# A change to a kernel

A Trainium2 kernel in raw Bass. Each change is traced through the code before it is run; then its result is given, and at the end why.

## The inputs

From the reference program:

~~~python
D_MODEL = 1024
BATCH = 1
SEQ = 256
DEPTH = 2
GRID_W = 64
CTX_LEN = 256
N_MIXERS = 2
N_RET_LAYERS = (DEPTH + 1) // 2
N_DIFF_LAYERS = DEPTH // 2
RET_HEADS = 4
RET_DK = D_MODEL // RET_HEADS
RET_DV = 2 * RET_DK
RET_CHUNK = 128
RET_IN = 2 * RET_HEADS * RET_DK + 3 * RET_HEADS * RET_DV
DIFF_HEADS = 8
DIFF_D = D_MODEL // (2 * DIFF_HEADS)
DIFF_Q_BLOCK = 128
FFN_HIDDEN = ((8 * D_MODEL // 3 + 127) // 128) * 128
CONV_W = 3
ROPE_BASE = 10000.0
EPS = 1e-6
DEPTH_2 = 1
HEAD_DIM = 64
N_HEADS_A = 8
N_HEADS_B = 8
D_A = N_HEADS_A * HEAD_DIM
D_B = N_HEADS_B * HEAD_DIM
N_IDX_HEADS = 8
IDX_DIM = 64
D_RNN = 512
N_RNN_BLOCKS = 8
RNN_BLOCK = D_RNN // N_RNN_BLOCKS
CONV_WIDTH = 4
LRU_C = 8.0
D_FF = 4 * D_MODEL
MOBA_BLOCK = 256
MOBA_TOPK = 3
DSA_MAX_TOPK = 256
Q_BLOCK = 128
N_BUCKETS = 32
MAX_DISTANCE = 128
N_BRANCHES = 3
N_ATTN_HEADS = N_HEADS_A + N_HEADS_B
NEG = -1e30
D_IN = sum(IN_SPLITS)
IN_OFFSETS = tuple(int(o) for o in np.cumsum(IN_SPLITS)[:-1])
def setup_inputs(seed=0):
    out = dict(first_inputs(seed))
    for name, value in second_inputs(seed + 1).items():
        if name != "x":
            out[name + "_2"] = value
    return out
def setup_inputs(seed=0):
    import zlib
    import numpy as np
    out = dict(_drawn_inputs(seed))
    spreads = {}
    factors = {'diff_lq1': 2.963,
     'diff_lk1': 4.29,
     'diff_lq2': 2.922,
     'diff_lk2': 3.953,
     'ffn_conv_b': 5.168,
     'b_r_2': 8.0,
     'b_i_2': 4.522}
    for name, (base, spread) in spreads.items():
        noise = np.random.default_rng([zlib.crc32(name.encode()), seed]).standard_normal(out[name].shape)
        drawn = base * np.exp(spread * noise) if base else spread * noise
        out[name] = __import__('jax').numpy.asarray(drawn.astype(out[name].dtype))
    for name, factor in factors.items():
        out[name] = (out[name] * factor).astype(out[name].dtype)
    return out
~~~

## The kernel

This version passes the check below. Parts that the changes do not touch are left out, as marked.

~~~python
import math
from contextlib import ExitStack
import numpy as np
import concourse.bass as bass
from concourse import mybir
ALU = mybir.AluOpType
ACT = mybir.ActivationFunctionType
AX = mybir.AxisListType
F32 = mybir.dt.float32
F32R = mybir.dt.float32r
BF16 = mybir.dt.bfloat16
P = 128
D = 1024
KD = D // P
SEQ, CTX = 256, 256
TOK = SEQ + CTX
EPS = 1e-6
NEG = -1e30
RH, RDK, RDV = 4, 256, 512
# ... lines 20 to 28 left out
UNIT = 1024
SLOTS = 4
# ... lines 31 to 39 left out
def rope_tables(width):
    half = width // 2
    inv = (10000.0 ** (-np.arange(0, half, 2, dtype=np.float32) / np.float32(half))).astype(np.float32)
    t = np.arange(SEQ)
    cos, sin = np.zeros((SEQ, width), np.float32), np.zeros((SEQ, width), np.float32)
    for n, pos in enumerate((t // GRID_W, t % GRID_W)):
        ang = pos.astype(np.float32)[:, None] * inv[None, :]
        c, s = np.cos(ang), np.sin(ang)
        cos[:, n * half:(n + 1) * half] = np.concatenate([c, c], 1)
        sin[:, n * half:(n + 1) * half] = np.concatenate([-s, s], 1)
    return cos, sin
def shape_constants():
    p = np.arange(P)[:, None].astype(np.float32)
    u = np.arange(512)[None, :].astype(np.float32)
    fwd, bwd = u - p, 384 + p - u
    dist = np.stack([np.maximum(fwd, 0), np.maximum(bwd, 0)], 1)
    mask = np.stack([(fwd >= 0)[:, 0:128], (bwd >= 0)[:, 384:512]], 1).astype(np.float32)
# ... lines 57 to 62 stand in the diff
    n = np.maximum(dist2, 0)
    exact = BUCKETS // 2
    nf = np.maximum(n, 1).astype(np.float32)
    large = exact + (np.log(nf / np.float32(exact)) / np.float32(math.log(MAX_DIST / exact))
                     * np.float32(BUCKETS - exact)).astype(np.int32)
    bucket = np.where(n < exact, n, np.minimum(large, BUCKETS - 1))
    hot = np.zeros((BUCKETS + 1, 384), np.float32)
    hot[bucket, np.arange(384)] = 1.0
    hot[:, dist2 < 0] = 0.0
    hot[BUCKETS, dist2 < 0] = 1.0
    pick = np.zeros((P, 4), np.float32)
# ... lines 74 to 76 left out
    rows8 = np.zeros((P, 8), np.float32)
    select = np.zeros((P, 2, 32), np.float32)
    for c in range(2):
        select[:, c, c] = 1.0
        for q in range(4):
            rows8[32 * q + c, 4 * c + q] = 1.0
    return {
# ... lines 84 to 90 stand in the diff
    }
FWD_BLOCKS = [(0, 0, 256, 0), (1, 128, 128, 0), (2, 0, 256, 256), (3, 0, 256, 128), (2, 256, 256, 0), (3, 384, 128, 0)]
BWD_BLOCKS = [(0, 0, 128, 384), (1, 0, 256, 256), (2, 0, 256, 128), (3, 0, 256, 0), (2, 256, 128, 384), (3, 256, 256, 256)]
# ... lines 94 to 102 left out
GATES = [q for q, (_, n) in enumerate(MODS) if n % 3 == 2]
# ... lines 104 to 110 left out
    def mark(self, ins, sem):
        ins.then_inc(sem, 1)
        self.n[sem.name] = self.n.get(sem.name, 0) + 1
        self.last = sem
    def settle(self):
        if self.last is not None:
            self.eng.wait_ge(self.last, self.value(self.last))
# ... lines 118 to 127 left out
        self.base, self.i, self.per, self.start = 0, None, 0, 0
    def now(self):
        return self.base if self.i is None else self.base + self.i * self.per
    def next(self):
        v = self.now()
        self.base += 1
        return v
# ... lines 135 to 140 left out
def ds(i, n):
    return slice(i, i + n) if isinstance(i, int) else bass.ds(i, n)
def build(nc, a, out):
    ctx = ExitStack()
    with ctx:
        def sb(name, shape, dt=F32):
            return ctx.enter_context(nc.sbuf_tensor(name, shape, dt))
        def sem(name):
            return ctx.enter_context(nc.semaphore(name))
# ... lines 150 to 152 left out
        wh = sb("wh", [P, SLOTS, UNIT], F32R)
        wl = sb("wl", [P, SLOTS, UNIT], F32R)
        uh = sb("uh", [P, KD, TOK], F32R)
        ul = sb("ul", [P, KD, TOK], F32R)
        ah = sb("ah", [P, SLOTS, TOK], F32R)
        al = sb("al", [P, SLOTS, TOK], F32R)
        c32 = sb("cvec", [P, KD, 32])
# ... lines 160 to 162 left out
        ident = sb("ident", [P, P])
# ... lines 164 to 183 left out
        ps = ctx.enter_context(nc.psum_tensor("ps", [P, 8, 512], F32))
        def area(kb, *shape):
            n = int(np.prod(shape))
            o = int(kb * 256)
            assert o + n <= ARENA, (kb, shape)
            v = arena[:, o:o + n]
            if len(shape) == 1:
                return v
            names = "abcd"[:len(shape)]
            return v.rearrange(f"p ({' '.join(names)}) -> p {' '.join(names)}",
                               **dict(zip(names[1:], shape[1:])))
        yt = area(0, 16, TOK)
        qk = area(32, 4, 512)
        pf, pb = area(32, 1280), area(37, 1280)
# ... lines 198 to 204 stand in the diff
        vres = res[:, 0:2, :].rearrange("p a (b c) -> p (a b) c", b=2)
        sgf = res[:, 2:4, :].rearrange("p a (b c) -> p (a b) c", b=2)
        kdist = kret[:, 0:1024].rearrange("p (a b) -> p a b", a=2)
        kmask = kret[:, 1024:1280].rearrange("p (a b) -> p a b", a=2)
        kcos = kret[:, 1280:1792].rearrange("p (a b) -> p a b", a=2)
        ksin = kret[:, 1792:2304].rearrange("p (a b) -> p a b", a=2)
# ... lines 211 to 216 left out
        rows_a, xt = [area(8 + 4 * t, D) for t in range(4)], area(24, KD, TOK)
        first = [area(kb, UNIT) for kb in (0, 4, 40, 44, 54, 58, 71, 75)]
        norm_b = (area(60, KD, SEQ), [area(kb, D) for kb in (32, 36, 0, 4)])
# ... lines 220 to 224 left out
        hid = area(0, FT, TOK)
        hid2 = area(0, FT, SEQ)
        hid3 = area(0, MT, SEQ)
        lin = area(60, 2, 2, TOK)
# ... lines 229 to 232 left out
        dkt = area(14, 2, TOK)
        dvs = [area(18, 4, 256), area(40, 4, 256)]
        dpr = area(22, 2, 4, TOK)
# ... lines 236 to 263 left out
        def conv_col(n, k):
            return fcol[:, ds(k + 16, 1)] if n == TOK else fcol2[:, ds(k, 1)]
# ... lines 266 to 268 left out
        main, side = 0, 4
# ... lines 270 to 291 left out
        xt_act, xt_vec = sem("xt_act"), sem("xt_vec")
        rows_in = (sem("x_in"), sem("ctx_in"))
        hi_done = sem("hi_done")
        lo_done = sem("lo_done")
        ak_hi, ak_lo = sem("ak_hi"), sem("ak_lo")
        unit_used = sem("unit_used")
        turned = sem("turned")
        act_evac = sem("act_evac")
        emptied = sem("emptied")
        act_own = sem("act_own")
        vec_own = sem("vec_own")
# ... lines 303 to 310 left out
        ada_turned, ada_taken = sem("ada_turned"), sem("ada_taken")
        row_rms, xn_ready = sem("row_rms"), sem("xn_ready")
# ... lines 313 to 319 stand in the diff
        y_turned, yt_act, yt_vec = sem("y_turned"), sem("yt_act"), sem("yt_vec")
        ada_summed, ada_added, mods_kept = sem("ada_summed"), sem("ada_added"), sem("mods_kept")
# ... lines 322 to 336 left out
        qk_rot = sem("qk_rot")
# ... lines 338 to 377 left out
        def _(sp):
            S = Count()
            def load(parts):
                s = S.next()
                for j in range(SLOTS):
                    sp.wait_ge(lo_done, s * SLOTS + (j - SLOTS + 1))
# ... lines 384 to 490 left out
        def _(pe):
            S, G, A = Count(), Count(), Count()
# ... lines 493 to 498 left out
            def three(o, lh, ll, rh, rl, first, last):
                pe.matmul(o, lh, rh, start=first, stop=False)
                pe.matmul(o, lh, rl, start=False, stop=False)
                return pe.matmul(o, ll, rh, start=False, stop=last)
            def units(fresh=False):
                s = S.next()
                for j in range(SLOTS):
                    pe.wait_ge(lo_done, s * SLOTS + (j + 1))
# ... lines 507 to 509 left out
            def step_tokens(tiles, n=512, skip=lambda t: 0, fresh=False):
                hb = open_group()
                for j in units(fresh):
# ... lines 513 to 519 left out
                    mm.then_inc(unit_used, 1)
            def step_features(n, fresh=False):
                hb = open_group()
                for j in units(fresh):
# ... lines 524 to 529 left out
                    mm.then_inc(unit_used, 1)
# ... lines 531 to 543 left out
            def step_down(bank0, tiles, first, last, late=True, kt=None, half=False, src=None, finish=False, apart=False):
# ... lines 545 to 548 left out
                for p, some in enumerate(passes):
# ... lines 550 to 552 left out
                    for j in range(SLOTS):
                        if p == 0:
                            pe.wait_ge(lo_done, s * SLOTS + (j + 1))
# ... lines 556 to 566 left out
                        if p == len(passes) - 1:
                            mm.then_inc(unit_used, 1)
                        elif j == SLOTS - 1:
                            mm.then_inc(rows_done, 1)
            def finish_apart(bank0, tiles):
                for c in range(2):
                    for j in range(SLOTS):
                        for t in tiles:
                            mm = three(ps[:, bank0(t) + c, :], ah[:, j, t * P:(t + 1) * P], al[:, j, t * P:(t + 1) * P],
                                       wh[:, j, c * 512:c * 512 + 512], wl[:, j, c * 512:c * 512 + 512], False, j == SLOTS - 1)
                        if c:
                            mm.then_inc(unit_used, 1)
                        elif j == SLOTS - 1:
                            mm.then_inc(half_done, 1)
            def turn_rows(batch, n, loads):
                pe.wait_ge(rows_loaded[batch], 16 * loads)
                begin_row()
                pe.transpose(ps[:, side, 0:n], rows[0:n, batch, :], ident[0:n, 0:n]).then_inc(turned, 1)
            row_groups = Count()
            def begin_row():
                G.next()
# ... lines 588 to 590 left out
            def turn_normed(ahead, first, second):
                halves = [open_group()]
                turned_norms[0] += 1
                def turn(half, t, f):
                    return pe.transpose(turned_tile(halves[half], f, t * P, (t + 1) * P), xn[:, t, f * P:(f + 1) * P], ident[:, :])
                n = 3 * turned_norms[0] - 2
                keep_clock(ps[:, halves[0] + 3, 384:TOK], ahead)
# ... lines 598 to 600 left out
                keep_clock(ps[:, halves[0] + 3, 384:TOK], first)
                halves.append(open_group())
                for f in range(4, KD):
                    turn(1, 0, f)
                keep_clock(ps[:, halves[0] + 3, 384:TOK], second)
                for f in range(KD):
# ... lines 607 to 611 left out
            def keep_clock(o, n):
                for _ in range(n):
                    pe.matmul(o, ident[:, :], ident[:, :], start=True, stop=True)
            def all_emptied():
                pe.wait_ge(emptied, G.now())
            pe.wait_ge(ident_loaded, 16)
            def turn_part(tile0, xns, hb):
                for t in range(2):
                    pe.wait_ge(xn_ready, tile0 + t + 1)
                    for f in range(KD):
                        mm = pe.transpose(normed_out(hb, f)[:, t * P:(t + 1) * P], xns[t][:, f * P:(f + 1) * P], ident[:, :])
# ... lines 623 to 635 left out
                turn_ada(n, side + 1)
            def turn_table():
                pe.wait_ge(hot_loaded, 32)
# ... lines 639 to 657 stand in the diff
            keep_clock(ps[:, side + 3, 384:TOK], 8)
            for u in range(2):
                first_ada(0, u)
            turn_part(0, rows_a[0:2], main)
            turn_rows(2, 96, 2)
            keep_clock(ps[:, side + 2, 384:TOK], 4)
# ... lines 664 to 668 left out
            pe.wait_ge(xt_vec, 1)
            turn_part(2, rows_a[2:4], main)
            keep_clock(ps[:, side + 2, 384:TOK], 4)
# ... lines 672 to 682 left out
            def dense_tokens(half):
                G.next()
                base = S.next() * SLOTS
                for j in range(SLOTS):
                    pe.wait_ge(lo_done, base + j + 1)
                    for k in range(2):
                        f = 2 * j + k
                        for t in range(4):
                            mm = three(ps[:, half + t, :], uh[:, f, t * P:(t + 1) * P], ul[:, f, t * P:(t + 1) * P],
# ... lines 692 to 697 stand in the diff
                    for x in range(4):
                        mm = pe.matmul(ps[32 * x:32 * x + 32, half + 3, 0:256], select[:, c, :], sums[q][:, c, x * 256:(x + 1) * 256],
                                       start=c == 0, stop=c == 1)
# ... lines 701 to 706 left out
            def turn_gate(q, half):
                pe.wait_ge(ada_taken, 5 + q)
                pe.transpose(ps[0:16, half + 3, 256:256 + P], gate_cols, ident[:, :]).then_inc(gate_turned, 1)
# ... lines 710 to 717 left out
                        turn_gate(q, half)
            def mods_emptied(q):
# ... lines 720 to 731 stand in the diff
                    n = 256 if k < 2 else 512
                    for f in range(2):
                        mm = pe.matmul(o, qkt[:, 2 + f, k * P:(k + 1) * P], qkt[:, f, 0:n], start=f == 0, stop=f == 1)
                mm.then_inc(scored, 1)
            def attend(v0, reads, tiles, half):
                for t in tiles:
                    for n, (c, k) in enumerate(reads[t]):
# ... lines 739 to 741 left out
            def attend_split(h, z, reads, tiles, half):
                pe.wait_ge(v_low, h + 1)
                pe.wait_ge(p_low, 2 * h + z + 1)
                for t in tiles:
                    for n, (c, k) in enumerate(reads[t]):
# ... lines 747 to 750 left out
                        mm = three(ps[:, half + t % 2, :], ph, (pfl, pbl)[z][:, c:c + P], ah[:, k, :], al[:, k, :],
                                   n == 0, n == len(reads[t]) - 1)
                mm.then_inc(attended, 1)
            def turn_y(pair, half):
                for f in range(4):
                    for t in range(2):
                        c = (f % 2) * SEQ + t * P
                        mm = pe.transpose(ps[:, half + f // 2, c:c + P], sgf[:, 2 * pair + t, f * P:(f + 1) * P], ident[:, :])
                mm.then_inc(y_turned, 1)
# ... lines 760 to 775 stand in the diff
                        elif j == 1:
                            pe.wait_ge(gated, 4 * h - 1)
# ... lines 778 to 780 left out
                if h:
                    y_taken(2 * h - 1)
# ... lines 783 to 786 left out
                for j in dense_tokens(side):
                    if j == 0:
# ... lines 789 to 806 stand in the diff
                        score_tiles((0, 1, 2), side)
                    elif j == 1:
# ... lines 809 to 811 left out
                for j in dense_tokens(side):
# ... lines 813 to 826 left out
            def project_rows(half, part):
                for s in range(RH):
                    x = A.next()
                    base = S.next() * SLOTS
                    for j in range(SLOTS):
                        pe.wait_ge(lo_done, base + j + 1)
                        pe.wait_ge(ak_lo, x * SLOTS + j + 1)
                        for t in range(2):
                            o = part * SEQ + t * P
                            for c in range(2):
                                mm = three(ps[:, half + 2 * t + c, :], ah[:, j, o:o + P], al[:, j, o:o + P],
                                           wh[:, j, c * 512:(c + 1) * 512], wl[:, j, c * 512:(c + 1) * 512],
                                           s == 0 and j == 0, s == RH - 1 and j == SLOTS - 1)
                        mm.then_inc(unit_used, 1)
                        yield s, j
            mods_emptied(6)
            pe.wait_ge(gated, 4 * RH - 2)
            last = G.now()
            G.next()
            for s, j in project_rows(main, 0):
# ... lines 847 to 855 left out
                elif (s, j) == (1, 2):
                    y_taken(2 * RH - 1)
                    turn_y(1, side)
            G.next()
            y_taken(2 * RH)
# ... lines 861 to 864 left out
            def dense_features(half, passes=((0, TOK),), fresh=0):
                g = G.next()
# ... lines 867 to 869 left out
                for x, (c, n) in enumerate(passes):
                    for j in range(SLOTS):
                        pe.wait_ge(lo_done, base + j + 1)
                        if fresh:
                            pe.wait_ge(part_low, SLOTS * (fresh + x - 1) + j + 1)
# ... lines 875 to 880 left out
                        if x == len(passes) - 1:
                            mm.then_inc(unit_used, 1)
                        yield SLOTS * x + j
            first_up = G.now()
            pe.wait_ge(part_low, 3 * SLOTS)
            for i in range(11):
# ... lines 887 to 893 left out
                if i == 1:
                    pe.wait_ge(part_low, 4 * SLOTS)
# ... lines 896 to 925 left out
            def project_parts(x_half, c_half):
                bank0 = lambda t: (x_half, c_half)[t // 2] + 2 * (t % 2)
                x, base = A.next(), S.next() * SLOTS
                for tiles in ((0, 1), (2, 3)):
                    open_group()
                    for j in range(SLOTS):
                        pe.wait_ge(lo_done, base + j + 1)
# ... lines 933 to 937 left out
                        if tiles[0]:
                            mm.then_inc(unit_used, 1)
# ... lines 940 to 947 left out
                for tiles in ((0, 1), (2, 3)):
                    for j in range(SLOTS):
                        pe.wait_ge(lo_done, base + j + 1)
# ... lines 951 to 955 left out
                        if tiles[0]:
                            mm.then_inc(unit_used, 1)
# ... lines 958 to 966 left out
            def turn_qk(i):
                pe.wait_ge(qk_rot, RH + i + 1)
# ... lines 969 to 1015 left out
            def project_qk(i):
# ... lines 1017 to 1021 left out
                else:
                    pe.wait_ge(emptied, g - 2)
                    pe.wait_ge(part_low, 5 * SLOTS)
                base = S.next() * SLOTS
                passes = ((0, 1, 2, 3),) if i else ((0, 1), (2, 3))
                for x, tiles in enumerate(passes):
                    for j in range(SLOTS):
                        pe.wait_ge(lo_done, base + j + 1)
                        if x:
                            pe.wait_ge(part_low, 5 * SLOTS + j + 1)
# ... lines 1032 to 1038 left out
                        if x == len(passes) - 1:
                            mm.then_inc(unit_used, 1)
                        yield SLOTS * x + j
            def project_v(i):
# ... lines 1043 to 1047 left out
                for j in units():
# ... lines 1049 to 1055 left out
                    mm.then_inc(unit_used, 1)
# ... lines 1057 to 1070 left out
            def heads_apart(units):
                for c in range(2):
                    for j in units:
# ... lines 1074 to 1076 left out
                        if c:
                            mm.then_inc(unit_used, 1)
                        elif j == units[-1]:
                            mm.then_inc(half_done, 1)
            def project_heads():
# ... lines 1082 to 1084 left out
                for s in range(2):
                    base = S.next() * SLOTS
                    for half in (range(0, 2), range(2, 4)):
                        apart = s == 1 and half[0] == 2
                        for z in ((0,), (1,)) if apart else ((0, 1),):
# ... lines 1090 to 1092 left out
                            for j in half:
                                pe.wait_ge(lo_done, base + j + 1)
# ... lines 1095 to 1100 left out
                                if 1 in z:
                                    mm.then_inc(unit_used, 1)
# ... lines 1103 to 1149 left out
            def mix_step(kind, n=512, fresh=False):
# ... lines 1151 to 1153 left out
                for j in units(fresh):
# ... lines 1155 to 1165 left out
                    mm.then_inc(unit_used, 1)
                    yield j, 4 - half
            def other_emptied():
                pe.wait_ge(emptied, G.now() - 1)
# ... lines 1170 to 1305 left out
            def rows_by_tile(half, lh8, ll8, kt, first, last, done, apart=False):
                base = S.next() * SLOTS
                for t in range(2):
# ... lines 1309 to 1311 left out
                    for j in range(SLOTS):
                        pe.wait_ge(lo_done, base + j + 1)
# ... lines 1314 to 1317 left out
                        if t:
                            mm.then_inc(unit_used, 1)
# ... lines 1320 to 1322 left out
            def tile_apart(half, lh8, ll8, kt):
                for c in range(2):
                    for j in range(SLOTS):
                        mm = three(ps[:, half + 2 + c, :], lh8[:, kt + j, P:2 * P], ll8[:, kt + j, P:2 * P],
                                   wh[:, j, c * 512:(c + 1) * 512], wl[:, j, c * 512:(c + 1) * 512], False, j == SLOTS - 1)
                        if c:
                            mm.then_inc(unit_used, 1)
# ... lines 1330 to 1369 left out
        def _(act):
# ... lines 1371 to 1373 left out
            A = Count()
            norms = [0]
            def split(size=UNIT, late=None, n=0, units=range(SLOTS)):
                s = W.next() if units[-1] == SLOTS - 1 else W.now()
                if late:
                    A.next()
                for j in units:
                    act.wait_ge(raw_loaded[j], s * 32 + 32)
                    if not (isinstance(s, int) and s == 0):
                        act.wait_ge(unit_used, s * SLOTS + (j - SLOTS + 1))
                    T.mark(act.activation(wh[:, j, 0:size], raw[:, j, 0:size], ACT.Copy), hi_done)
                    if late:
                        T.mark(act.activation(ah[:, j, 0:n], late(j), ACT.Copy), ak_hi)
            def step_full():
# ... lines 1388 to 1390 left out
                act.wait_ge(unit_used, S.next() * SLOTS + SLOTS)
# ... lines 1392 to 1412 left out
            def apply_even(p, j, hb, x, k):
                if j == 0:
                    act.wait_ge(part_turned, p + 1)
                if p:
                    act.wait_ge(part_low, SLOTS * (p - 1) + j + 1)
# ... lines 1418 to 1422 left out
            def split_rows(part, s, units):
                W.next() if units[-1] == SLOTS - 1 else None
                step = S_RETO + RH * part + s
                for j in units:
                    act.wait_ge(raw_loaded[j], step * 32 + 32)
                    act.wait_ge(unit_used, step * SLOTS + (j - SLOTS + 1))
# ... lines 1429 to 1472 left out
            def prep():
                norms[0] += 1
                act.wait_ge(acol_ready, norms[0])
                for q in range(SLOTS):
# ... lines 1477 to 1486 left out
                    T.mark(act.activation(pair_of(uh, q), pair_of(normed, q), ACT.Copy), u_high)
                    if q in (1, 2):
                        split(units=range(1 + q, 2 + q))
            def start_late(src, n, done):
# ... lines 1491 to 1494 left out
                for j in range(SLOTS):
                    T.mark(act.activation(ah[:, j, 0:n], src(j), ACT.Copy), ak_hi)
# ... lines 1497 to 1510 left out
            def keep_xt(z):
                act.wait_ge(part_turned, z + 1)
                T.mark(act.activation(xt[:, 0:KD:2, z * SEQ:(z + 1) * SEQ],
                                      ps[:, main:main + 2, :].rearrange("p b (c n) -> p (b c) n", c=2), ACT.Copy), xt_act)
            def apply_first(j, parts=(0, 1)):
                f = 2 * j
                for k in parts:
# ... lines 1518 to 1522 left out
                    T.mark(act.activation(uh[:, f:f + 2, k * SEQ:(k + 1) * SEQ], xt[:, f:f + 2, k * SEQ:(k + 1) * SEQ], ACT.Copy), part_hi)
# ... lines 1524 to 1541 left out
            for n in (2, 3):
                keep_ada(n, side + 5 - n)
                split(units=range(n, n + 1))
                norms[0] += 1
                act.wait_ge(acol_ready, norms[0])
# ... lines 1547 to 1555 stand in the diff
                T.mark(act.activation(yt[:, 4 * h:4 * h + 2, o:o + SEQ], ps[:, half, :].rearrange("p (f n) -> p f n", f=2), ACT.Copy), yt_act)
            def rms_attended(n, half):
                act.wait_ge(attended, n + 1)
# ... lines 1559 to 1565 left out
            def keep_mods(q, half):
                act.wait_ge(ada_added, q + 1)
                act.wait_ge(ada_turned, 4 + q)
                T.mark(act.activation(adas[:, 0, :], ps[:, half + 3, 0:256], ACT.Copy), mods_kept)
            def keep_gate(q, half):
# ... lines 1571 to 1575 left out
                T.mark(act.activation(grow, ps[0:16, half + 3, 256:256 + P], ACT.Copy), gate_kept)
            def silu_gate(dst):
                hb = step_full()
                T.mark(act.activation(dst, ps[:, hb:hb + 4, :], ACT.Silu), act_evac)
            split(units=range(0, 3))
            for h in range(RH):
                def ahead(units):
                    split(units=units) if h < RH - 1 else split_rows(0, 0, units)
                if h:
# ... lines 1585 to 1587 left out
                    rms_attended(4 * h - 2, side)
                    split(units=range(1, 2))
                    rms_attended(4 * h - 1, side)
# ... lines 1591 to 1597 stand in the diff
                                          scale=lgt[:, 4, h + 4 * z:h + 4 * z + 1]), (act_own, decay_exp)[z])
                split(units=range(0, 1))
# ... lines 1600 to 1609 stand in the diff
                if h < RH - 1:
                    T.mark(act.activation(ah[:, 0:2, :], ps[:, hb:hb + 2, :], ACT.Copy), v_high)
                    T.mark(act.activation(ah[:, 2:4, :], ps[:, hb + 2:hb + 4, :], ACT.Copy), act_evac)
                else:
                    T.mark(act.activation(vres[:, 0:2, :], ps[:, hb:hb + 2, :], ACT.Copy), act_evac)
                split(units=range(3, 4))
                split(units=range(0, 2))
                if h < RH - 1:
                    act.wait_ge(decayed, 3 * h + 3)
                    T.mark(act.activation(pfh[:, :], pf, ACT.Copy), p_high)
                    T.mark(act.activation(pbh[0][:, :], pb[:, 0:768], ACT.Copy), act_own)
                    T.mark(act.activation(pbh[1][:, :], pb[:, 768:1280], ACT.Copy), p_high)
# ... lines 1622 to 1654 left out
            act.wait_ge(unit_used, (S_RETO + RH) * SLOTS)
# ... lines 1656 to 1687 left out
            def rows_full(part):
# ... lines 1689 to 1691 left out
                else:
                    act.wait_ge(unit_used, S.now() * SLOTS)
# ... lines 1694 to 1726 left out
            for i in range(11):
                if i == 0:
                    act.wait_ge(unit_used, S_UP0 * SLOTS)
# ... lines 1730 to 1766 left out
            act.wait_ge(unit_used, S_DIF * SLOTS)
# ... lines 1768 to 2095 left out
        def _(vec):
# ... lines 2097 to 2099 left out
            def split(size=UNIT, late=None, n=0, units=range(SLOTS)):
                s = W.next() if units[-1] == SLOTS - 1 else W.now()
                x = A.next() if late else None
                for j in units:
                    vec.wait_ge(hi_done, s * SLOTS + (j + 1))
                    T.mark(vec.tensor_tensor(wl[:, j, 0:size], raw[:, j, 0:size], wh[:, j, 0:size], ALU.subtract), lo_done)
                    if late:
                        vec.wait_ge(ak_hi, x * SLOTS + (j + 1))
                        T.mark(vec.tensor_tensor(al[:, j, 0:n], late(j), ah[:, j, 0:n], ALU.subtract), ak_lo)
            def step_full():
# ... lines 2110 to 2112 left out
                vec.wait_ge(unit_used, S.next() * SLOTS + SLOTS)
# ... lines 2114 to 2123 left out
            def act_read():
                vec.wait_ge(act_evac, E.next() + 1)
# ... lines 2126 to 2249 left out
            A = Count()
            def log_sigmoid():
# ... lines 2252 to 2257 left out
                own(vec.tensor_scalar(s, e, 2.0, None, ALU.add))
# ... lines 2259 to 2262 left out
                for n in (15, 13, 11, 9, 7, 5, 3):
                    own(vec.scalar_tensor_tensor(out=q, in0=q, scalar=1.0 / n, in1=e, op0=ALU.add, op1=ALU.mult))
                own(vec.scalar_tensor_tensor(out=q, in0=q, scalar=1.0, in1=s, op0=ALU.add, op1=ALU.mult))
                own(vec.tensor_scalar(s, lgt[:, 0, :], 0.0, None, ALU.min))
                T.mark(vec.scalar_tensor_tensor(out=lgt[:, 4, :], in0=q, scalar=-2.0, in1=s, op0=ALU.mult, op1=ALU.add), lg_ready)
            def keep_xt(z):
                vec.wait_ge(part_turned, z + 1)
                T.mark(vec.tensor_copy(xt[:, 1:KD:2, z * SEQ:(z + 1) * SEQ],
                                       ps[:, main + 2:main + 4, :].rearrange("p b (c n) -> p (b c) n", c=2)), xt_vec)
            def first_scales(f0, f1):
                T.settle()
                for k in range(2):
                    c = slice(f0, f1)
                    T.mark(vec.scalar_tensor_tensor(out=acol[:, k, c], in0=mcols(k, 8, 8)[:, c], scalar=1.0,
                                                    in1=gcol[:, c], op0=ALU.add, op1=ALU.mult), (vec_own, acol_ready)[k])
                T.settle()
            def apply_first(j, parts=(0, 1)):
# ... lines 2280 to 2282 left out
                for k in parts:
                    x = xt[:, f + 1, k * SEQ:(k + 1) * SEQ]
                    T.mark(vec.tensor_scalar(x, x, acol[:, k, f + 1:f + 2], mcols(k, f + 1, 1), ALU.mult, ALU.add), part_odd)
# ... lines 2286 to 2288 left out
                for k in parts:
                    vec.wait_ge(part_hi, 2 * j + k + 1)
                    o = slice(k * SEQ, (k + 1) * SEQ)
                    T.mark(vec.tensor_tensor(ul[:, f:f + 2, o], xt[:, f:f + 2, o], uh[:, f:f + 2, o], ALU.subtract), part_low)
# ... lines 2293 to 2319 left out
            def start_late(src, n):
                x = A.next()
                T.settle()
# ... lines 2323 to 2350 stand in the diff
            def masks(h):
                vec.wait_ge(decay_exp, h + 1)
                T.mark(vec.tensor_tensor(dec[:, 0, 0:128], dec[:, 0, 0:128], kmask[:, 0, :], ALU.mult), vec_own)
                T.mark(vec.tensor_tensor(dec[:, 1, 384:512], dec[:, 1, 384:512], kmask[:, 1, :], ALU.mult), vec_own)
                T.settle()
            def decay(tiles, half):
                todo = []
                for z, blocks in enumerate((FWD_BLOCKS, BWD_BLOCKS)):
# ... lines 2359 to 2363 left out
                for n, (z, o, kt, q0, w, d0) in enumerate(todo):
                    src = ps[:, half, kt * SEQ + q0:kt * SEQ + q0 + w] if kt < 2 else ps[:, half + 3 - kt, q0:q0 + w]
                    T.mark(vec.scalar_tensor_tensor(out=(pf, pb)[z][:, o:o + w], in0=src,
                                                    scalar=RDK ** -0.5, in1=dec[:, z, d0:d0 + w],
                                                    op0=ALU.mult, op1=ALU.mult), decayed if n == len(todo) - 1 else vec_own)
            def gate(n, half):
# ... lines 2370 to 2378 left out
                if backward:
                    T.settle()
                    T.mark(vec.tensor_tensor(sgf[:, 2 * pair:2 * pair + 2, :], sgf[:, 2 * pair:2 * pair + 2, :],
                                             sgb[:, 2 * pair:2 * pair + 2, :], ALU.add), gated)
            split(units=range(0, 3))
            for h in range(RH):
# ... lines 2385 to 2403 left out
                split(units=range(0, 1))
                if h:
# ... lines 2406 to 2417 stand in the diff
                if h < RH - 1:
                    vec.wait_ge(v_high, h + 1)
# ... lines 2420 to 2477 left out
            def project(source, n, nt, gate_dmas):
                T.settle()
                split(512, lambda j: source(4 + j // 2), n)
                with vec.Fori(0, 3) as i:
                    W.enter(i, 1)
                    A.enter(i, 1)
                    T.enter(i, {lo_done: 4, ak_lo: 4})
# ... lines 2485 to 2633 left out
            def take_qk():
                step_full()
                for t in range(2):
                    z4 = ps[:, heads_q + t, :].rearrange("p (z h x n) -> p z h x n", z=8, h=2, x=2)
                    r4 = drot[:, t, :].rearrange("p (z h x n) -> p z h x n", z=8, h=2, x=2)
                    s3 = dsin[:, t, :].rearrange("p (h x n) -> p h x n", h=2, x=2)
# ... lines 2640 to 3008 left out
            vec.wait_ge(unit_used, S.now() * SLOTS)
# ... lines 3010 to 3059 left out
            vec.wait_ge(unit_used, S.now() * SLOTS)
# ... lines 3061 to 3064 left out
        def _(pool):
# ... lines 3066 to 3076 left out
            pool.dma_start(ident[:, :], a["k_ident"]).then_inc(ident_loaded, 16)
# ... lines 3078 to 3089 left out
            for z, name in enumerate(("ret_decay_f", "ret_decay_b")):
                pool.dma_start(lgt[:, 0, 4 * z:4 * z + 4], a[name].to_broadcast([P, RH])).then_inc(decay_loaded, 16)
            def load_gates(l, conds, part, gain):
                for c in range(conds):
                    pool.dma_start(gb[:, c, :], mods[l, c, part * D:(part + 1) * D].unsqueeze(0).to_broadcast([P, D])).then_inc(gate_loaded, 16)
                pool.dma_start(gn, a["norm_g"][l, gain].unsqueeze(0).to_broadcast([P, D])).then_inc(gate_loaded, 16)
# ... lines 3096 to 3106 left out
            def store_rows(piece):
# ... lines 3108 to 3110 left out
                pool.dma_start(zrow[:, r:r + P // 16, :], zst.unsqueeze(1).to_broadcast([2 * NH, P // 16, 384])).then_inc(zrow_stored, 16)
# ... lines 3112 to 3114 left out
            for u in range(8 * len(MODS)):
# ... lines 3116 to 3120 left out
                if u == 57:
                    pool.wait_ge(unit_used, (S_RETO + 2) * SLOTS)
# ... lines 3123 to 3125 left out
                if u == 61:
                    pool.wait_ge(unit_used, S_UP0 * SLOTS + 1)
# ... lines 3128 to 3131 left out
            for z, name in enumerate(("diff_lq1", "diff_lq2", "diff_lk1", "diff_lk2")):
                pool.dma_start(lamq[:, z, :], a[name].to_broadcast([P, DD])).then_inc(lam_loaded, 16)
            pool.wait_ge(unit_used, S_DIF * SLOTS + 1)
            load_gates(1, 1, 2, 1)
            pool.wait_ge(unit_used, S_UP1 * SLOTS + 1)
            load_gates(1, 1, 5, 3)
            pool.wait_ge(unit_used, S_MIX * SLOTS + 1)
# ... lines 3139 to 3150 left out
            pool.wait_ge(unit_used, S_MUP * SLOTS + 1)
            pool.dma_start(gn, a["final_norm_g_2"].unsqueeze(0).to_broadcast([P, D])).then_inc(gain_loaded, 16)
# ... lines 3153 to 3165 left out
~~~

## The check

Each version is built for the chip and then run in the instruction-level simulator with its race detector on. The run must end, and the outputs must be finite and agree with the reference within bounds. A version can fail by a data race, a semaphore race, a deadlock, NaN or inf, wrong values, a read of memory that it has not written, or a refusal by the build. The simulator fills memory that was never written with NaN and refuses most reads of bytes that still belong to an earlier tile. The race detector takes semaphore waits and drains, with what follows from them, as order. Queue order serves between TensorE's matmuls and transposes, except in the row-tile case below; on another engine it does not order a compute instruction's write after an earlier compute instruction's read, whatever the distance. It also counts as data races, when nothing orders them, two engines on one PSUM bank and 32-partition quadrant, reads included; two matmuls from different row tiles of one tiling mode into one bank and quadrant; and two Pool instructions in which different Q7 cores both read or both write the same 16 partitions, the cores being counted from each operand's start partition. A wait on an engine's compute instruction covers its earlier compute instructions. Most reads of SBUF or PSUM bytes last written under another tensor's name are refused, padding included.

## Change 1, to the kernel above

~~~diff
--- before.py
+++ after.py
@@ -57,6 +57,7 @@
     rc, rs = rope_tables(RDK)
     dc, ds = rope_tables(DD)
     tile2 = lambda a: a.reshape(2, P, -1).transpose(1, 0, 2).reshape(P, -1)
+    swapped = np.concatenate([rs.reshape(SEQ, 2, 2, 64)[:, :, 1:], rs.reshape(SEQ, 2, 2, 64)[:, :, :1]], 2).reshape(SEQ, RDK)
     t = np.arange(SEQ)
     causal = np.where(t[None, :] <= t[:, None], 0.0, NEG).astype(np.float32)
     dist2 = 255 - np.arange(384)
@@ -84,7 +85,7 @@
         "k_pick": np.ascontiguousarray(np.concatenate([pick, rows8, select.reshape(P, -1)], 1)),
         "k_ident": np.eye(P, dtype=np.float32),
         "k_ret": np.ascontiguousarray(np.concatenate(
-            [dist.reshape(P, -1), mask.reshape(P, -1), tile2(rc), tile2(rs)], 1)),
+            [dist.reshape(P, -1), mask.reshape(P, -1), tile2(rc.T), tile2(swapped.T)], 1)),
         "k_dif": np.ascontiguousarray(np.concatenate([tile2(dc), tile2(ds)], 1)),
         "k_causal": np.ascontiguousarray(tile2(causal)),
         "k_hot": hot,
@@ -198,7 +199,6 @@
         qkt = area(42, 4, 512)
         pfl, pbl = split_area("pfl", 32, 1280), split_area("pbl", 37, 1280)
         pfh, pbh = split_area("pfh", 42, 1280), (split_area("pbh0", 47, 768), split_area("pbh1", 58, 512))
-        rtmp = area(42, 512)
         sgb = area(50, 4, 512)
         dec = area(58, 2, 512)
         kret = area(62, 2304)
@@ -313,7 +313,6 @@
         part_turned, part_odd = sem("part_turned"), sem("part_odd")
         part_hi, part_low = sem("part_hi"), sem("part_low")
         y_rms, y_gated, h_done = sem("y_rms"), sem("y_gated"), sem("h_done")
-        qkt_turned, qkt_act, qkt_vec = sem("qkt_turned"), sem("qkt_act"), sem("qkt_vec")
         scored, decayed = sem("scored"), sem("decayed")
         v_high, v_low, p_high, p_low = sem("v_high"), sem("v_low"), sem("p_high"), sem("p_low")
         attended, gate_rms, gated = sem("attended"), sem("gate_rms"), sem("gated")
@@ -639,19 +638,25 @@
                 pe.wait_ge(tab_set, 1)
                 begin_row()
                 pe.matmul(ps[0:16, side, 0:384], tab, hot, start=True, stop=True).then_inc(turned, 1)
+            def qk_product(half, j, k, m, c, n):
+                f, o = 2 * j + k, k * 512 + m * P
+                return three(ps[:, half + m, c:c + n], wh[:, j, o:o + P], wl[:, j, o:o + P], uh[:, f, c:c + n], ul[:, f, c:c + n],
+                             f == 0, f == KD - 1)
             def dense_first(half):
                 G.next()
                 S.next()
                 for j in range(SLOTS):
                     pe.wait_ge(lo_done, j + 1)
                     for z in range(2):
-                        pe.wait_ge(part_low, 2 * j + z + 1)
+                        pe.wait_ge(part_low, 2 * j + z + 1 if j == 0 else 2 * j + 2)
                         if (j, z) == (0, 1):
                             pe.wait_ge(xt_vec, 2)
-                        for i, (t, k) in enumerate(((2 * z, 0), (2 * z + 1, 0), (2 * z, 1), (2 * z + 1, 1))):
-                            f = 2 * j + k
-                            mm = three(ps[:, half + t, :], uh[:, f, t * P:(t + 1) * P], ul[:, f, t * P:(t + 1) * P],
-                                       wh[:, j, k * 512:(k + 1) * 512], wl[:, j, k * 512:(k + 1) * 512], f == 0, f == KD - 1)
+                        for i in range(4):
+                            if j == 0:
+                                for m in (2 * (i % 2), 2 * (i % 2) + 1):
+                                    mm = qk_product(half, j, i // 2, m, z * SEQ, SEQ)
+                            else:
+                                mm = qk_product(half, j, z, i, 0, TOK)
                             if z and i == 3:
                                 mm.then_inc(unit_used, 1)
                             yield j, z, i
@@ -692,6 +697,16 @@
                                        wh[:, j, k * 512:(k + 1) * 512], wl[:, j, k * 512:(k + 1) * 512], f == 0, f == KD - 1)
                     mm.then_inc(unit_used, 1)
                     yield j
+            def dense_qk(half):
+                G.next()
+                base = S.next() * SLOTS
+                for j in range(SLOTS):
+                    pe.wait_ge(lo_done, base + j + 1)
+                    for k in range(2):
+                        for m in range(4):
+                            mm = qk_product(half, j, k, m, 0, TOK)
+                    mm.then_inc(unit_used, 1)
+                    yield j
             def add_rows(q, half):
                 pe.wait_ge(ada_summed, 8 * q + 8)
                 for c in range(2):
@@ -720,12 +735,6 @@
                 pe.wait_ge(ada_taken, 5 + q)
                 if q in GATES:
                     pe.wait_ge(gate_kept, GATES.index(q) + 1)
-            def turn_q(h, z, half):
-                for f in range(2):
-                    for t in range(4):
-                        b = 2 * z + f
-                        mm = pe.transpose(ps[:, half + f, t * P:(t + 1) * P], qk[:, t, b * P:(b + 1) * P], ident[:, :])
-                mm.then_inc(qkt_turned, 1)
             def score_tiles(tiles, half):
                 for k in tiles:
                     o = ps[:, half, k * SEQ:(k + 1) * SEQ] if k < 2 else ps[:, half + 3 - k, :]
@@ -760,16 +769,13 @@
             def y_taken(n):
                 pe.wait_ge(yt_act, n)
                 pe.wait_ge(yt_vec, n)
-            def qkt_taken(n):
-                pe.wait_ge(qkt_act, n)
-                pe.wait_ge(qkt_vec, n)
             for h in range(RH):
                 d = 4 * h
                 dense = G.now() if h else 6
                 if h:
                     mods_emptied(2 * h - 2)
                     pe.wait_ge(gated, 4 * h - 2)
-                    for j in dense_tokens(main):
+                    for j in dense_qk(main):
                         if j == 0:
                             pe.wait_ge(emptied, dense)
                             attend_split(h - 1, 1, BWD_READS, (0, 1), side)
@@ -789,18 +795,11 @@
                         pe.wait_ge(emptied, dense + 1)
                         if h:
                             turn_y(1, main)
-                    elif j == 1:
-                        if h:
-                            y_taken(2 * h)
-                        pe.wait_ge(qk_rot, h + 1)
-                        turn_q(h, 0, main)
-                    elif j == 2:
-                        qkt_taken(2 * h + 1)
-                        turn_q(h, 1, main)
                     host_mods(d + 1, j, main)
                 if h:
                     mods_emptied(2 * h - 1)
-                qkt_taken(2 * h + 2)
+                    y_taken(2 * h)
+                pe.wait_ge(qk_rot, h + 1)
                 for j in dense_tokens(main):
                     if j == 0:
                         pe.wait_ge(emptied, dense + 2)
@@ -1547,9 +1546,6 @@
                 apply_first(n)
             act.wait_ge(const_loaded, 16)
             act.wait_ge(lg_ready, 1)
-            def take_qkt(n, half):
-                act.wait_ge(qkt_turned, n + 1)
-                T.mark(act.activation(qkt[:, 2 * (n % 2), :], ps[:, half, :], ACT.Copy), qkt_act)
             def take_y(n, half):
                 act.wait_ge(y_turned, n + 1)
                 h, o = n // 2, (n % 2) * SEQ
@@ -1591,7 +1587,7 @@
                     split(units=range(2, 3))
                     take_y(2 * h - 2, side + 2)
                 hb = step_full()
-                T.mark(act.activation(qk[:, 2:4, :], ps[:, hb + 2:hb + 4, :], ACT.Copy), act_evac)
+                T.mark(act.activation(qkt[:, :, SEQ:TOK], ps[:, hb:hb + 4, SEQ:TOK], ACT.Copy), act_evac)
                 split(units=range(3, 4))
                 for z in range(2):
                     T.mark(act.activation(dec[:, z, :], kdist[:, z, :], ACT.Exp,
@@ -1600,10 +1596,7 @@
                 if h:
                     take_y(2 * h - 1, main)
                     keep_mods(2 * h - 1, main)
-                split(units=range(1, 2))
-                take_qkt(2 * h, main)
-                split(units=range(2, 3))
-                take_qkt(2 * h + 1, main)
+                split(units=range(1, 3))
                 if 2 * h - 1 in GATES:
                     keep_gate(2 * h - 1, main)
                 hb = step_full()
@@ -2323,28 +2316,22 @@
                 for j in range(SLOTS):
                     vec.wait_ge(ak_hi, x * SLOTS + (j + 1))
                     T.mark(vec.tensor_tensor(al[:, j, 0:n], src(j), ah[:, j, 0:n], ALU.subtract), ak_lo)
-            def take_qkt(n, half):
-                vec.wait_ge(qkt_turned, n + 1)
-                T.mark(vec.tensor_copy(qkt[:, 2 * (n % 2) + 1, :], ps[:, half + 1, :]), qkt_vec)
             def take_y(n, half):
                 vec.wait_ge(y_turned, n + 1)
                 h, o = n // 2, (n % 2) * SEQ
                 T.mark(vec.tensor_copy(yt[:, 4 * h + 2:4 * h + 4, o:o + SEQ], ps[:, half + 1, :].rearrange("p (f n) -> p f n", f=2)), yt_vec)
             def rotate(h):
                 hb = step_full()
-                for t in range(2):
-                    q4 = ps[:, hb + t, :].rearrange("p (z h x n) -> p z h x n", z=2, h=2, x=2)
-                    r4 = qkt[:, t, :].rearrange("p (z h x n) -> p z h x n", z=2, h=2, x=2)
-                    s3 = ksin[:, t, :].rearrange("p (h x n) -> p h x n", h=2, x=2)
-                    T.mark(vec.tensor_tensor(qk[:, t, :].rearrange("p (z n) -> p z n", z=2),
-                                             ps[:, hb + t, :].rearrange("p (z n) -> p z n", z=2),
-                                             kcos[:, t, :].unsqueeze(1).to_broadcast([P, 2, 256]), ALU.mult), vec_own)
-                    for x in range(2):
-                        T.mark(vec.tensor_tensor(r4[:, :, :, x, :], q4[:, :, :, 1 - x, :],
-                                                 s3[:, :, x, :].unsqueeze(1).to_broadcast([P, 2, 2, 64]), ALU.mult), vec_own)
-                T.settle()
-                T.mark(vec.tensor_tensor(qk[:, 0, :], qk[:, 0, :], qkt[:, 0, :], ALU.add), vec_own)
-                T.mark(vec.tensor_tensor(qk[:, 1, :], qk[:, 1, :], qkt[:, 1, :], ALU.add), vec_own)
+                r, o = qkt[:, :, 0:SEQ], qk[:, :, 0:SEQ]
+                def by_pairs(x):
+                    return x.rearrange("p (z f) n -> p z f n", z=2)
+                T.mark(vec.tensor_tensor(by_pairs(r), by_pairs(ps[:, hb:hb + 4, 0:SEQ]), kcos.unsqueeze(1).to_broadcast([P, 2, 2, SEQ]), ALU.mult), vec_own)
+                for to in (0, 64):
+                    i, u = slice(64 - to, 128 - to), slice(to, to + 64)
+                    T.mark(vec.tensor_tensor(by_pairs(o[u]), by_pairs(ps[i, hb:hb + 4, 0:SEQ]),
+                                             ksin[i].unsqueeze(1).to_broadcast([64, 2, 2, SEQ]), ALU.mult), vec_own)
+                T.settle()
+                T.mark(vec.tensor_tensor(r, r, o, ALU.add), vec_own)
                 act_read()
                 tick(qk_rot)
                 tick(emptied)
@@ -2406,12 +2393,10 @@
                     take_y(2 * h - 1, main)
                 sum_slot(d + 1, 0)
                 sum_slot(d + 1, 1)
-                take_qkt(2 * h, main)
                 split(units=range(1, 2))
                 if h:
                     take_mods(2 * h - 1, main)
                 sum_slot(d + 1, 2)
-                take_qkt(2 * h + 1, main)
                 split(units=range(2, 3))
                 sum_slot(d + 1, 3)
                 hb = step_full()
~~~

### Trace

1. The diff, in order.
- Constants: `swapped` exchanges the two 64-wide halves of `rs`; `k_ret` now holds `rc.T` and `swapped.T`.
- `rtmp` goes, as do `qkt_turned`, `qkt_act`, `qkt_vec`.
- `qk_product` puts weights in the stationary operand and `uh`/`ul` in the moving one; output bank `half + m`, columns `c:c + n`.
- `dense_first`: at j = 0 two 256-column parts per bank, afterwards 512 columns.
- `dense_qk` replaces `dense_tokens(main)` for h > 0.
- `turn_q`, `qkt_taken` and both `take_qkt` go; PE waits on `qk_rot` before the third dense step.
- ScalarE copies `ps[:, hb:hb + 4, SEQ:TOK]` to `qkt[:, :, SEQ:TOK]`.
- VectorE `rotate` reads `ps[:, hb:hb + 4, 0:SEQ]` and writes `qkt[:, :, 0:SEQ]`, with `qk` as scratch.

2. Constants. `rc` is [256, 256]. `tile2(rc.T)` gives [128, 2, 256]: partition p, feature tile f, token n hold the cosine of feature 128f + p. Width 256 splits into two position halves of 128, each holding x = 0 on features 0..63 and x = 1 on 64..127, so one partition tile is one position half. Size stays 512 columns per table. `swapped` stores `rs[1-x]` at x. With `to = 0`, input partitions 64..127 multiply `ksin[64:128]` = `rs` of x = 0 (the -s entries) and land on 0..63. With `to = 64`, partitions 0..63 multiply +s and land on 64..127. That matches the old `q4[..., 1 - x, ...] * s3[..., x, ...]`. The rotation algebra holds.

3. Layout. Old `turn_q` sent block b = 2z + f to `qkt[2z + f]`; the new m runs over the same four 128-column blocks of the 512-column weight half, at `o = k * 512 + m * P`. m = 0, 1 are q and m = 2, 3 are k, going to `qkt[m]`. Score matmuls read `qkt[:, 2 + f, ...]` and `qkt[:, f, 0:n]`: same meaning. Contraction f = 2j + k goes 0..7. Context tokens 256..511 were unrotated before (t = 2, 3) and stay unrotated.

4. Operand legality in `rotate`. Each multiplication has one PSUM input and one SBUF input, both starting at partition 0 or both at 64, and a 64-partition output at 64 or 0. The final add takes two SBUF inputs, both from partition 0. `by_pairs` on PSUM has steps 1024, 512, 1 over 2, 2, 256; shapes agree with the broadcasts [P, 2, 2, 256] and [64, 2, 2, 256]. `T.settle()` stands before the add that reads `r` and `o`. Nothing illegal shows.

5. Does reuse of `qkt` hit live data? `qkt` is KiB 42..50, over `pfh` (42..47) and `pbh0` (47..50). In the h > 0 trip, PE issues `attend_split(h - 1, 1, BWD_READS, (0, 1), side)` at j = 0 of `dense_qk`, before that step's last `unit_used`. ScalarE and VectorE reach their writes only after `step_full`, whose line waits `unit_used` for the whole step. The wait covers the earlier PE reads of tiles (0, 1); the other tiles' lines are omitted. The bytes shown are released in time.

6. Do the removed waits leave scores early? `rotate` does `act_read()` before `tick(qk_rot)`, so `qk_rot >= h + 1` covers ScalarE's `qkt` columns 256..511 as well as VectorE's final add. PE now takes `pe.wait_ge(qk_rot, h + 1)` before the third dense step, and `score_tiles` follows. `y_taken(2 * h)` was moved, not lost; it still precedes the reuse of `main`. Closed.

7. `dense_first` waits. At j = 0, z = 0 waits `part_low >= 1` and uses tokens 0..255; z = 1 waits 2 for 256..511. At j = 1 both z wait 4, and j = 3 waits 8, so the 512-column reads have both token parts. Unit increments occur once per j (z = 1, i = 3): four in all. Closed.

8. Accumulation bits in `dense_first`: does starting the second half of a bank harm the first? Trace bank half + 0. j = 0, z = 0, i = 0: f = 0, start True, columns 0..255. i = 2: f = 1, accumulates there. z = 1, i = 0: f = 0 again, start True, columns 256..511. The Trainium skill's PSUM page says such a matmul clears the written bits over the whole 2 KiB bank in the written quadrants, not merely its own columns. Bits for 0..255 are now clear, their data kept. Next, j = 1, z = 0 gives f = 2 over columns 0..511 with start False: columns 0..255 overwrite. The contributions of f = 0 and f = 1 are lost for all 256 main tokens in all four banks. Head 0's q and k would be finite and wrong. `dense_qk` starts each bank once over 512 columns, so heads 1..3 escape this.

9. Who reads the four result banks, and when? Before the change ScalarE took `ps[:, hb + 2:hb + 4, :]` and VectorE took `hb + t` for t = 0, 1: disjoint banks. Now ScalarE reads
`ps[:, hb:hb + 4, SEQ:TOK]`
and VectorE reads
`ps[:, hb:hb + 4, 0:SEQ]`.
Same step, same `hb`: at h = 0 both are on banks hb..hb+3, all four quadrants. Disjoint columns do not help: the PSUM page (the Trainium skill) counts collisions by bank and quadrant, including a ScalarE read against a VectorE read, and the check counts reads too.

10. Is there an order between those reads? ScalarE: `hb = step_full()` (waits `unit_used`), then the copy, which raises `act_evac`. VectorE: `hb = step_full()` (same `unit_used`), then three multiplications. Its `act_read()`, the wait on `act_evac`, comes only after those and the add. In the other direction ScalarE has no wait on `qk_rot` or on a `vec_own` value between its `step_full` and the copy. `unit_used` orders both behind PE but not against each other. The last trip, h = 3, has the same pair. Part of each `step_full` and lines 2385 to 2403 are not printed, but the pair is unordered in everything printed.

11. Weighing. Two faults stand: cleared bits lose two of eight contraction tiles for head 0; and the unordered ScalarE and VectorE reads of four shared PSUM banks, met in every trip and raised by the detector during the run. The forecast is a PSUM bank race.

Verdict before the run: it fails with a data race (chance of passing: 2 in 100).

### Result

The version failed with a data race.

~~~text
PsumBankConflict: PSUM bank conflict (core 0): PE WRITE(ps) and the earlier DVE READ(ps) both use PSUM bank 2, partitions 0-31, and nothing orders them: the earlier instruction is DVE instruction #22 and engine PE is only synchronized with DVE instructions through #21.
Prior Instruction I-11999 : DVE TensorCopy wait:S[part_turned]>=2 out=[dt.float32@arena_set+6912:[[20224, 128], [1024, 4], [1, 256]]] in=[dt.float32@ps_set+1024:[[4096, 128], [1, 1024]]]  update:S[xt_vec]++1
Current Instruction I-1129 :  PE Matmult out=[dt.float32@ps_set+1024:[[4096, 128], [1, 256]]] in=[dt.float32r@uh_set:[[4096, 128], [1, 256]], dt.float32r@wh_set+256:[[4096, 128], [1, 128]]] start_tensor_calc=True stop_tensor_calc=False tile_size=(128, 128) tile_position=(0, 0) 
~~~

## Trying a fix

The current instruction is PE's first write to bank 2 in `dense_first`, `start_tensor_calc=True`, columns 0..255. The prior one is DVE #22, `keep_xt(1)`, reading banks 2 and 3 and raising `xt_vec`; PE knows DVE only through #21. The old z = 0 pass used banks 0 and 1, so `xt_vec >= 2` could wait for z = 1. In `qk_product` m picks the bank, so i = 1 of z = 0 already writes banks 2 and 3. The wait must precede i = 1 of z = 0; `keep_xt(1)` needs only `part_turned >= 2`. The same restructuring brought two more bank faults. Step 8's cleared bits need one start per bank, on columns from 0. Step 10's unordered reads need `act_read()` before the PSUM multiplications; ScalarE's copy waits for nothing from `rotate`, so that place adds no cycle.

~~~diff
--- before.py
+++ after.py
@@ -642,5 +642,5 @@
                 f, o = 2 * j + k, k * 512 + m * P
                 return three(ps[:, half + m, c:c + n], wh[:, j, o:o + P], wl[:, j, o:o + P], uh[:, f, c:c + n], ul[:, f, c:c + n],
-                             f == 0, f == KD - 1)
+                             f == 0 and c == 0, f == KD - 1)
             def dense_first(half):
                 G.next()
@@ -650,5 +650,5 @@
                     for z in range(2):
                         pe.wait_ge(part_low, 2 * j + z + 1 if j == 0 else 2 * j + 2)
-                        if (j, z) == (0, 1):
+                        if (j, z) == (0, 0):
                             pe.wait_ge(xt_vec, 2)
                         for i in range(4):
@@ -2323,4 +2323,5 @@
             def rotate(h):
                 hb = step_full()
+                act_read()
                 r, o = qkt[:, :, 0:SEQ], qk[:, :, 0:SEQ]
                 def by_pairs(x):
@@ -2333,5 +2334,4 @@
                 T.settle()
                 T.mark(vec.tensor_tensor(r, r, o, ALU.add), vec_own)
-                act_read()
                 tick(qk_rot)
                 tick(emptied)
~~~

PE now passes `keep_xt(1)` before touching banks 2 and 3. Columns 256..511 find clear bits and overwrite without a second start, so the first half keeps its sums. `act_read()` is still called once per `rotate`, so its count holds, and `qk_rot` still covers the ScalarE copy. The risks are work hosted in the left-out lines that the earlier waits could block, and arena bytes under the wider `qkt` writes. Both look smaller than the chance of a pass. Chance of passing: 76 in 100.

The patched version passed the check.

The run confirms that the four hunks, which make three edits, together pass the check; none was tested alone, so the start-flag edit and the `act_read()` move are not proven separately, and the patched version was not run on a chip. The patch cures the fault and keeps the change. It gives up overlap: i = 0 of z = 0, which writes banks 0 and 1, now waits too, though a wait before i = 1 would do, and VectorE's PSUM reads follow ScalarE's copy. The argument before the run that the moved `act_read()` closes no cycle of waits rested partly on left-out `step_full` lines.

## Why change 1 failed

The rule, that two engines need an order on one bank and quadrant, stands in the check's text and the PSUM skill page. Before the change the wait for VectorE's read stood ahead of `dense_first`'s first write to its banks. A chip can be harmed: if the accesses overlap, that page gives `PSUM_COLLISION` and wrong read data, and a write that comes first destroys values still to be copied to `xt`.

The trace in hindsight. The outcome was reached by a wrong cause. The forecast rested on steps 9 and 10, the unordered ScalarE and VectorE reads; the message names PE against VectorE in `dense_first`.

Step 7, "`dense_first` waits ... Closed", is false: it checked `part_low` and left out `xt_vec`. Step 11, "Two faults stand", is false: the one that stopped the run was a third. Step 4 gives each multiplication "a 64-partition output"; the first has 128.

Steps 8 to 10 describe real further faults by the printed code and the PSUM page, though no run stopped on them and step 10 rests partly on left-out lines. The patched version has neither. Step 5 left the other tiles' release to omitted lines.

To carry over. When a matmul loop is re-indexed so that output banks are visited in a new order, find for each bank its first write and check that it is still ordered after every earlier access by another engine to that bank and quadrant.
